# A change to a kernel

A Trainium2 kernel in raw Bass. Each change is traced through the code before it is run; then its result is given, and at the end why.

## The inputs

From the reference program:

~~~python
D_MODEL = 1024
BATCH = 1
SEQ = 1024
DEPTH = 1
CTX_LEN = 256
GRID_W = 64
D_MIX = D_MODEL
RET_HEADS = 4
RET_DK = 64
RET_DV = 128
D_RET_QK = RET_HEADS * RET_DK
D_RET_V = RET_HEADS * RET_DV
FOURIER_GROUPS = 4
FOURIER_CH = 128
D_FOURIER = FOURIER_GROUPS * FOURIER_CH
D_IN = 2 * D_RET_QK + 3 * D_RET_V + D_FOURIER
D_FF = 2816
RET_CHUNK = 128
ROPE_BASE = 10000.0
N_MOD = 9
EPS = 1e-6
kernel_name = "hybrid_retention_fourier_macaron_dit_block"
_drawn_inputs = setup_inputs
def setup_inputs(seed: int = 0) -> dict:
    key = jax.random.key(seed)
    ks = jax.random.split(key, 18)
    f32 = jnp.float32
    nrm = lambda k, shape, s: (jax.random.normal(k, shape, f32) * s)
    gain = lambda k, shape: 1.0 + 0.02 * jax.random.normal(k, shape, f32)
    base_decay = jnp.log(1.0 - 2.0 ** (-5.0 - jnp.arange(RET_HEADS, dtype=f32)))
    ret_log_decay = base_decay[None, None, :] * (1.0 + 0.05 * jax.random.normal(ks[11], (DEPTH, 2, RET_HEADS), f32))
    return {
        "x": nrm(ks[0], (BATCH, SEQ, D_MODEL), 1.0),
        "c": nrm(ks[1], (BATCH, D_MODEL), 1.0),
        "ctx": nrm(ks[2], (BATCH, CTX_LEN, D_MODEL), 1.0),
        "c_ctx": nrm(ks[3], (D_MODEL,), 1.0),
        "w_mod": nrm(ks[4], (DEPTH, D_MODEL, N_MOD * D_MODEL), 0.5 * D_MODEL ** -0.5),
        "b_mod": nrm(ks[5], (DEPTH, N_MOD * D_MODEL), 0.02),
        "norm_ffn1": gain(ks[6], (DEPTH, D_MODEL)),
        "w13_ffn1": nrm(ks[7], (DEPTH, D_MODEL, 2 * D_FF), D_MODEL ** -0.5),
        "w2_ffn1": nrm(ks[8], (DEPTH, D_FF, D_MODEL), D_FF ** -0.5),
        "norm_mix": gain(ks[9], (DEPTH, D_MODEL)),
        "w_in": nrm(ks[10], (DEPTH, D_MODEL, D_IN), D_MODEL ** -0.5),
        "ret_log_decay": ret_log_decay,
        "w_out": nrm(ks[12], (DEPTH, D_MIX, D_MODEL), D_MIX ** -0.5),
        "norm_ffn2": gain(ks[13], (DEPTH, D_MODEL)),
        "w13_ffn2": nrm(ks[14], (DEPTH, D_MODEL, 2 * D_FF), D_MODEL ** -0.5),
        "w2_ffn2": nrm(ks[15], (DEPTH, D_FF, D_MODEL), D_FF ** -0.5),
        "norm_final": gain(ks[16], (D_MODEL,)),
    }
def setup_inputs(seed=0):
    import zlib
    import numpy as np
    out = dict(_drawn_inputs(seed))
    spreads = {}
    factors = {'norm_ffn1': 8.0, 'norm_mix': 32.967, 'norm_ffn2': 22.326, 'norm_final': 8.366}
    for name, (base, spread) in spreads.items():
        noise = np.random.default_rng([zlib.crc32(name.encode()), seed]).standard_normal(out[name].shape)
        drawn = base * np.exp(spread * noise) if base else spread * noise
        out[name] = __import__('jax').numpy.asarray(drawn.astype(out[name].dtype))
    for name, factor in factors.items():
        out[name] = (out[name] * factor).astype(out[name].dtype)
    return out
~~~

## The kernel

This version passes the check below. Parts that the changes do not touch are left out, as marked.

~~~python
from contextlib import ExitStack
import numpy as np
import concourse.bass as bass
from concourse import mybir
from concourse.alu_op_type import AluOpType as ALU
F32 = mybir.dt.float32
F32R = mybir.dt.float32r
ACT = mybir.ActivationFunctionType
P = 128
D = 1024
KT = D // P
SEQ, CTX = 1024, 256
# ... lines 13 to 17 left out
H, DK, DV = 4, 64, 128
FG, FC = 4, 128
CH = 128
NCH, NCC = SEQ // CH, CTX // CH
# ... lines 22 to 24 left out
HALF = 512
NQ = SEQ // 4
UP_UNITS = 6
U_FFN1 = 0
U_MIX = U_FFN1 + UP_UNITS * GROUPS
MIX_GROUPS = (("fu", 4), ("kc", 0), ("vc", 1), ("qk", 0), ("v", 1), ("gf", 2), ("gb", 3))
U_DFT = U_MIX + 4 * len(MIX_GROUPS)
# ... lines 32 to 37 stand in the diff
class Ffn:
    def __init__(self, tag, u0, chunks, gate, with_mods):
        self.tag, self.u0, self.chunks, self.gate, self.with_mods = tag, u0, chunks, gate, with_mods
        self.C = len(chunks)
        self.spans = ((0, 3, 2), (3, NMOD - 2, 1), (NMOD - 2, GROUPS - 1, 0)) if with_mods else ((0, GROUPS - 1, 0),)
class Norm:
    def __init__(self, tag, chunks, shift, scale, gain):
        self.tag, self.chunks, self.shift, self.scale, self.gain = tag, chunks, shift, scale, gain
        C = len(chunks)
        tiles = [(c, m) for m in range(KT) for c in range(C)] if tag == "b" else [(c, m) for c in range(C) for m in range(KT)]
        self.at = {x: n for n, x in enumerate(tiles)}
# ... lines 49 to 71 left out
def build(nc, t):
    ctx = ExitStack()
    with ctx:
        sem = lambda name: ctx.enter_context(nc.semaphore(name))
        slab = ctx.enter_context(nc.sbuf_tensor("slab", [P, 53000], F32))
        base = slab_offset(nc, slab)
        def place(name, words, offset, dtype=F32, shape=None):
            return nc.alloc_sbuf_tensor_at(name, [P, words] if shape is None else [P, *shape], dtype,
                                           offset=base + 4 * offset)
        o = 0
        h_lat = place("h_lat", 0, o, shape=[KT, SEQ]); o += KT * SEQ
        O_HCTX = o
# ... lines 84 to 90 left out
        O_R = o
# ... lines 92 to 99 left out
        def small(name, *shape):
            nonlocal o
            words = int(np.prod(shape))
            x = place(name, 0, o, shape=list(shape)); o += words + (-words) % 8
            return x
        mods = small("mods", NMOD, KT, 2)
        b_mod = small("b_mod", NMOD * KT)
        gains = small("gains", 4, KT)
        cond = small("cond", KT, 2)
        acol = small("acol", 3, KT, 2)
# ... lines 110 to 117 stand in the diff
        rs = small("rs", 2 * H)
        nmr = small("nmr", 2 * H)
        ones = small("ones", P)
        ident = small("ident", P)
        chan = small("chan", 2 * FC)
        O_ROPE = o
        rope = small("rope", NCH, 2, DK // 2)
        rtmp = small("rtmp", 2, 2 * H, DK // 2)
# ... lines 126 to 128 left out
        qk = place("qk", 0, O_R, shape=[NCH, HALF])
        ab_out = place("ab_out", 0, O_R, shape=[4, UNIT])
        kc = place("kc", 0, O_R + 4096, shape=[NCC, H * DK])
        v = place("v", 0, O_R + 4608, shape=[NCH + NCC, HALF])
        ut = place("ut", 0, O_R + 4608, shape=[FG, SEQ])
        gbuf_a = place("gbuf_a", 0, O_R + 9728, shape=[2, HALF])
        gbuf_b = place("gbuf_b", 0, O_HCTX, shape=[4, HALF])
        q = O_X
        ret_hi = place("ret_hi", 0, q, F32R, [H, SEQ]); q += H * SEQ
# ... lines 138 to 154 stand in the diff
        df_lo = place("df_lo", 0, q, F32R, [4, UNIT]); q += 4096
        z_hi = place("z_hi", 0, q, F32R, [4, 2, 2, FC]); q += 2048
        z_lo = place("z_lo", 0, q, F32R, [4, 2, 2, FC]); q += 2048
        assert q <= O_X + 2 * KT * TOK
        four_hi = place("four_hi", 0, O_R, F32R, [FG, SEQ])
        four_lo = place("four_lo", 0, O_R + 4096, F32R, [FG, SEQ])
        abuf = place("abuf", 0, O_R + 8192, shape=[4, 2, 2, FC])
        zf = place("zf", 0, O_HCTX, shape=[4, 2, 2, FC])
        ebuf = place("ebuf", 0, O_ROPE, shape=[2, 2, 2, FC])
        ps = ctx.enter_context(nc.psum_tensor("ps", [P, 8, HALF], F32))
        ab_dram = nc.dram_tensor("ab_dram", (NCH, P, UNIT), F32).ap()
        gate_dram = nc.dram_tensor("gate_dram", (NCH, P, 2, HALF), F32).ap()
        stage_in = [sem(f"stage_in{i}") for i in range(SLOTS)]
        hi_done, lo_done, mix_unit = sem("hi_done"), sem("lo_done"), sem("mix_unit")
        mod_in = [sem(f"mod_in{i}") for i in range(2)]
        mod_mm, mod_ready = sem("mod_mm"), sem("mod_ready")
        gate_ready = sem("gate_ready")
        mod_chain = sem("mod_chain")
        ctx_in, x_in, small_in, cond_ready, ones_set = (sem(n) for n in ("ctx_in", "x_in", "small_in", "cond_ready", "ones_set"))
        pre_in = [sem(f"pre_in{i}") for i in range(4)]
        rope_in = sem("rope_in")
        dve_step, act_prep = sem("dve_step"), sem("act_prep")
        FFN = [Ffn("1", U_FFN1, ALL, 0, True), Ffn("2", U_FFN2, LAT, 1, False)]
        for f in FFN:
            f.up_done, f.silu_done, f.mult_done, f.ghi_done, f.glo_done, f.down_done, f.acc_done = (
                sem(n + f.tag) for n in ("up_done", "silu_done", "mult_done", "ghi_done", "glo_done", "down_done", "acc_done"))
# ... lines 181 to 186 left out
        for tag, chunks, shift, scale, gain in (("a", ALL, 0, 1, 0), ("m", ALL, 3, 4, 1), ("b", LAT, 6, 7, 2), ("f", LAT, None, None, 3)):
# ... lines 188 to 190 left out
            n.total = [place(f"total{c}_{tag}", 0, at, shape=[chunks[c][1]]) for c, at in enumerate(sums)]
            n.scaled = [place(f"scaled{j}_{tag}", 0, at, shape=[HALF]) for j, at in enumerate(scaled)]
            n.sq, n.add, n.stat, n.var, n.root, n.rec, n.t, n.hi, n.lo = (
                sem(s + "_" + tag) for s in ("n_sq", "n_add", "n_stat", "n_var", "n_root", "n_rec", "n_t", "n_hi", "n_lo"))
            NORM[tag] = n
        mix_mm, mix_act, mix_dve = sem("mix_mm"), sem("mix_act"), sem("mix_dve")
        ab_spill = [sem(f"ab_spill{i}") for i in range(4)]
        gate_spill = [sem(f"gate_spill{i}") for i in range(6)]
# ... lines 199 to 206 stand in the diff
            sem(n) for n in ("ab_in", "z_done", "zhi_done", "zlo_done", "f_mm", "fhi_done", "flo_done"))
        out_mm, out_acc = sem("out_mm"), sem("out_acc")
        fin_done, stored = sem("fin_done"), sem("stored")
        block = ctx.enter_context(nc.Block())
# ... lines 211 to 213 left out
        outs = []
# ... lines 215 to 227 left out
        for n, (kind, i, banks, who) in enumerate(outs):
# ... lines 229 to 241 left out
        def _(sp):
            def unit(u, src, more=0):
                s = u % SLOTS
                sp.wait_ge(lo_done, more + (u - SLOTS + 1 + LO_BIAS))
                sp.dma_start(stage[:, s, :], src).then_inc(stage_in[s], 16)
# ... lines 247 to 253 stand in the diff
                sp.dma_start(h_lat[:, m:m + 2, :], t["x"][m:m + 2].rearrange("m p c -> p m c")).then_inc(x_in, 16)
            sp.dma_start(h_ctx[:, :, :], t["ctx"].rearrange("m p c -> p m c")).then_inc(ctx_in, 16)
            for n in range(4):
                sp.dma_start(mod_pre[:, 4 * n:4 * n + 4, :],
                             t["w_mod01"][4 * n:4 * n + 4].rearrange("n p c -> p n c")).then_inc(pre_in[n], 16)
            def mod_row(group, k):
                sp.wait_ge(mod_chain, KT * group + (k + 1))
                sp.dma_start(mod_stage[:, k % 2, :], t["w_mod"][bass.ds(KT * group + k, 1)].rearrange("o p c -> (o p) c"))\
# ... lines 262 to 284 left out
            for g, (name, cols) in enumerate(MIX_GROUPS):
                for u in range(4):
                    unit(U_MIX + 4 * g + u, t["w_in"][cols, u])
                if g == 0:
                    sp.wait_ge(NORM["m"].lo, KT * 3)
                    sp.dma_start(rope[:, :, :, :], t["rope"]).then_inc(rope_in, 16)
# ... lines 291 to 297 stand in the diff
                if i >= 2:
                    sp.wait_ge(y_done, i - 1)
                sp.dma_start(gin[:, i % 2, :, :], gate_dram[i]).then_inc(gate_in[i % 2], 16)
            unit(U_DFT + 3, t["dft"][3])
            for n in range(4):
                sp.wait_ge(ab_spill[n], 16 * 2)
            for g in range(FG):
                if g == 0:
                    sp.wait_ge(y_mm, NCH)
                    sp.wait_ge(ylo_done, NCH)
                else:
                    sp.wait_ge(z_done, g)
# ... lines 310 to 317 left out
            for c in range(2):
                for m in range(KT):
                    sp.wait_ge(fin_done, c * KT + m + 1)
                    sp.dma_start(t["out"][m, :, c * HALF:(c + 1) * HALF], h_lat[:, m, c * HALF:(c + 1) * HALF]).then_inc(stored, 16)
            sp.wait_ge(stored, 16 * 2 * KT)
        @block.tensor
        def _(pe):
            def sum_partitions(n, c):
                size = n.chunks[c][1]
                pe.wait_ge(n.add, n.added[c])
# ... lines 328 to 330 left out
            def mod_tile(w, col):
                for k in range(KT):
                    mm = pe.matmul(col, w[:, k * P:(k + 1) * P], cond[:, k, :], start=(k == 0), stop=(k == KT - 1))
                return mm
            def ffn(f, n, behind):
                C = f.C
                def down(i, c, m):
                    start, size, _ = f.chunks[c]
                    s4, s5 = (ring(f.u0 + u) % SLOTS for u in (4, 5))
                    step = c * KT + m
# ... lines 341 to 350 left out
                    for j, s in enumerate((s4, s5)):
                        mm = mm3(pe, ps[:, b, 0:size], w_hi[:, s, w], w_lo[:, s, w],
                                 g_hi[:, j, start:start + size], g_lo[:, j, start:start + size], j == 0, j == 1)
                    mm.then_inc(f.down_done, 1)
                def body(i, mod, last=False):
                    for u in range(4):
                        s = ring(f.u0 + u) % SLOTS
                        pe.wait_ge(lo_done, UP_UNITS * i + (f.u0 + u + 1 + LO_BIAS))
                        for c, (start, size, _) in enumerate(f.chunks):
# ... lines 360 to 366 left out
                            for k in range(KT):
# ... lines 368 to 370 left out
                                mm = mm3(pe, ps[:, b, 0:size], w_hi[:, s, w], w_lo[:, s, w],
                                         x_hi[:, k, start:start + size], x_lo[:, k, start:start + size], k == 0, k == KT - 1)
                            mm.then_inc(f.up_done, 1)
                    if mod:
                        pe.wait_ge(mod_chain, KT * i + (KT + 2))
                        pe.wait_ge(mod_ready, i + 2)
                        for n_ in range(KT):
                            for which in range(mod):
                                acc = mod_acc_ctx if which else mod_acc_lat
                                mm = pe.matmul(ps[:, 6, 2 * n_ + which:2 * n_ + which + 1], acc[:, n_ * P:(n_ + 1) * P],
# ... lines 381 to 398 left out
            for n in range(2 * KT):
                if n % 4 == 0:
                    pe.wait_ge(pre_in[n // 4], 16)
                mm = mod_tile(mod_pre[:, n, :], ps[:, 4 + n // KT, 2 * (n % KT):2 * (n % KT) + 2])
# ... lines 403 to 413 left out
            for g, (name, _) in enumerate(MIX_GROUPS):
                for u in range(4):
# ... lines 416 to 418 left out
                    for kk in range(2):
# ... lines 420 to 427 left out
                        for n in range(n_out):
# ... lines 429 to 431 left out
                            if name == "fu":
                                fg, c = n // 2, n % 2
                                w = slice(w0 + fg * FC, w0 + (fg + 1) * FC)
                                mm = mm3(pe, ps[:, n, :], w_hi[:, s, w], w_lo[:, s, w],
                                         x_hi[:, k, c * HALF:(c + 1) * HALF], x_lo[:, k, c * HALF:(c + 1) * HALF], k == 0, k == KT - 1)
                            else:
# ... lines 438 to 440 left out
                                mm = mm3(pe, ps[:, bank, 0:w.stop - w.start], x_hi[:, k, tok], x_lo[:, k, tok],
                                         w_hi[:, s, w], w_lo[:, s, w], k == 0, k == KT - 1)
                            if k == KT - 1:
                                mm.then_inc(mix_mm, 1)
                    if u < 3:
                        mm.then_inc(mix_unit, 1)
                if name == "vc":
# ... lines 448 to 450 left out
                    for n in range(NCH):
                        banks_free("ab", n)
                        for fg in range(FG):
                            mm = pe.matmul(ps[:, 4 + 2 * (n % 2) + fg // 2, (fg % 2) * 2 * FC:(fg % 2 + 1) * 2 * FC],
                                           ut[:, fg, n * P:(n + 1) * P], chan[:, :], start=True, stop=True)
# ... lines 456 to 488 stand in the diff
            for i in range(NCH):
                pe.wait_ge(t_act, i + 1)
# ... lines 491 to 516 stand in the diff
            for fg in range(FG):
                pe.wait_ge(zlo_done, fg + 1)
                for s in range(4):
# ... lines 520 to 523 left out
                    for ta in range(4):
                        w = z_hi[:, s, ta // 2, ta % 2, :], z_lo[:, s, ta // 2, ta % 2, :]
                        cols = slice(s * NQ, (s + 1) * NQ)
                        mm = mm3(pe, ps[:, b, 0:NQ], *w, df_hi[:, ta, cols], df_lo[:, ta, cols], ta == 0, ta == 3)
                    mm.then_inc(f_mm, 1)
            pe.wait_ge(flo_done, 4 * FG)
            for m in range(KT):
# ... lines 531 to 533 left out
                for c in range(2):
# ... lines 535 to 538 left out
                    for k in range(KT):
                        xh, xl = (ret_hi[:, k, cols], ret_lo[:, k, cols]) if k < H else (four_hi[:, k - H, cols], four_lo[:, k - H, cols])
                        w = slice(k * P, (k + 1) * P)
                        mm = mm3(pe, ps[:, n % 4, :], w_hi[:, s, w], w_lo[:, s, w], xh, xl, k == 0, k == KT - 1)
                    mm.then_inc(out_mm, 1)
# ... lines 544 to 547 left out
        def _(act):
# ... lines 549 to 553 left out
            def square(n, c, m):
                if m == 0:
                    dst = n.total[c][:, :]
                else:
# ... lines 558 to 560 left out
                    dst = n.square[r % 2][:, 0:n.chunks[c][1]]
# ... lines 562 to 609 left out
                with act.Fori(0, GROUPS - 1) as i:
                    body(i, False)
                body(GROUPS - 1, True)
# ... lines 613 to 619 stand in the diff
            n = NORM["a"]
            act.wait_ge(x_in, 16 * KT // 2)
            for c in range(2):
# ... lines 623 to 635 left out
            def copy_out(kind, i):
                mm, who, _, _ = order[kind, i]
                if who != "a":
                    return
                act.wait_ge(mix_mm, mm)
                if kind == "fu":
                    act.activation(ut[:, i // 2, (i % 2) * HALF:(i % 2 + 1) * HALF], ps[:, i, :], ACT.Copy).then_inc(mix_act, 1)
                elif kind == "kc":
                    act.activation(kc[:, i, :], ps[:, i, 0:H * DK], ACT.Copy, scale=DK ** -0.5).then_inc(mix_act, 1)
                elif kind == "vc":
                    act.activation(v[:, NCH + i, :], ps[:, 2 + i, :], ACT.Copy).then_inc(mix_act, 1)
                elif kind == "ab":
# ... lines 648 to 650 left out
                    act.activation(ab_out[:, i % 4, :].rearrange("p (b c) -> p b c", b=2), ps[:, b:b + 2, :], ACT.Copy).then_inc(mix_act, 1)
                    act.wait_ge(mix_act, order[kind, i][2])
                    act.dma_start(ab_dram[i], ab_out[:, i % 4, :]).then_inc(ab_spill[i % 4], 16)
                elif kind == "qk":
# ... lines 655 to 658 left out
                    act.activation(qk[:, i, H * DK:HALF], ps[:, i, H * DK:HALF], ACT.Copy, scale=DK ** -0.5).then_inc(mix_act, 1)
                elif kind == "v":
                    act.activation(v[:, i, :], ps[:, i, :], ACT.Copy).then_inc(mix_act, 1)
                else:
                    n = i + (NCH if kind == "gb" else 0)
                    if n >= 6:
                        act.wait_ge(gate_spill[n % 6], 16 * (n // 6))
                    gb = gbuf_a[:, n % 6, :] if n % 6 < 2 else gbuf_b[:, n % 6 - 2, :]
                    act.activation(gb, ps[:, i, :], ACT.Silu).then_inc(mix_act, 1)
                    act.wait_ge(mix_act, order[kind, i][2])
                    act.dma_start(gate_dram[i, :, n // NCH, :], gb).then_inc(gate_spill[n % 6], 16)
            for g, (name, _) in enumerate(MIX_GROUPS):
# ... lines 671 to 678 left out
                if U + 3 < U_DFT:
                    act.wait_ge(mix_mm, order[name, n_out - 1][0])
                    hi(U + 3)
# ... lines 682 to 725 stand in the diff
                hi(U_DFT + u, dst=df_hi[:, u, :])
            for u in range(3):
                hi(U_OUT + u)
            for fg in range(FG):
# ... lines 730 to 732 left out
                act.activation(z_hi[:, :, :, :, :], zf[:, :, :, :, :], ACT.Copy).then_inc(zhi_done, 1)
                for s in range(4):
                    n = 4 * fg + s
                    act.wait_ge(f_mm, n + 1)
                    act.activation(four_hi[:, fg, s:SEQ:4], ps[:, n % 8, 0:NQ], ACT.Copy).then_inc(fhi_done, 1)
# ... lines 738 to 751 left out
        def _(pool):
            pool.memset(ones[:, :], 1.0).then_inc(ones_set, 1)
            def lo(u, i=None, dst=None, src=None):
# ... lines 755 to 758 left out
                pool.tensor_tensor(b, stage[:, s, :], a.bitcast(F32), ALU.subtract).then_inc(lo_done, 1)
            def add_square(n, c, m):
# ... lines 761 to 764 left out
                if r:
                    pool.wait_ge(n.add, r)
                pool.tensor_tensor(n.total[c][:, :], n.total[c][:, :], n.square[r % 2][:, 0:n.chunks[c][1]], ALU.add).then_inc(n.add, 1)
# ... lines 768 to 782 left out
                    add_square(NORM["a"], c, m)
            for u in range(SLOTS):
                lo(u)
# ... lines 786 to 791 stand in the diff
                lo(U_OUT + u)
            for fg in range(FG):
                pool.wait_ge(zhi_done, fg + 1)
                pool.tensor_tensor(z_lo[:, :, :, :, :].rearrange("p a b c d -> p (a b c d)"),
                                   zf[:, :, :, :, :].rearrange("p a b c d -> p (a b c d)"),
                                   z_hi[:, :, :, :, :].bitcast(F32).rearrange("p a b c d -> p (a b c d)"), ALU.subtract).then_inc(zlo_done, 1)
# ... lines 798 to 803 left out
        def _(dve):
            steps = [0]
            def step(ins):
                steps[0] += 1
                ins.then_inc(dve_step, 1)
                dve.wait_ge(dve_step, steps[0])
# ... lines 810 to 851 left out
            def ffn(f, behind):
# ... lines 853 to 873 left out
                def body(i, mod, last=False):
# ... lines 875 to 896 left out
                    if mod:
# ... lines 898 to 900 left out
                        dve.tensor_scalar(ghalf[:, 0, :, :], mods[:, 2, :, :], 0.5, None, ALU.mult).then_inc(gate_ready, 1)
# ... lines 902 to 921 left out
            dve.memset(rtmp[:, 0, 0, 1:2], 0.0).then_inc(mod_chain, 2)
            dve.memset(rtmp[:, 0, 0, 2:3], 0.0).then_inc(FFN[0].acc_done, 2 * 3)
            dve.memset(rtmp[:, 0, 0, 3:4], 0.0).then_inc(FFN[1].acc_done, 2 * 2)
# ... lines 925 to 933 stand in the diff
                rsqrt(n, c)
            for i in range(2):
                dve.wait_ge(mod_mm, i + 1)
# ... lines 937 to 943 left out
            def copy_out(kind, i):
                mm, who, _, _ = order[kind, i]
                if who != "d":
                    return
                dve.wait_ge(mix_mm, mm)
                if kind == "fu":
                    dve.tensor_copy(ut[:, i // 2, (i % 2) * HALF:(i % 2 + 1) * HALF], ps[:, i, :]).then_inc(mix_dve, 1)
                elif kind == "vc":
                    dve.tensor_copy(v[:, NCH + i, :], ps[:, 2 + i, :]).then_inc(mix_dve, 1)
                elif kind == "qk":
# ... lines 954 to 957 left out
                    dve.tensor_scalar(qk[:, i, H * DK:HALF], ps[:, i, H * DK:HALF], DK ** -0.5, None, ALU.mult).then_inc(mix_dve, 1)
                elif kind == "v":
                    dve.tensor_copy(v[:, i, :], ps[:, i, :]).then_inc(mix_dve, 1)
            def rotate(i):
# ... lines 962 to 971 left out
                dve.tensor_tensor(heads[:, :, 1, :], heads[:, :, 1, :], rtmp[:, 1, :, :], ALU.add).then_inc(rope_done, 1)
                dve.wait_ge(rope_done, i + 1)
            for g, (name, _) in enumerate(MIX_GROUPS):
                if name in ("gf", "gb"):
                    continue
                for i in range(NCC if name in ("kc", "vc") else 8):
                    copy_out(name, i)
                if name == "qk":
# ... lines 980 to 1041 stand in the diff
                step(a)
                dve.tensor_scalar(rs[:, :], mv[:, :, 1], EPS, None, ALU.add).then_inc(var_done, 1)
# ... lines 1044 to 1059 stand in the diff
                step(dve.tensor_tensor(ebuf[:, :, :, :, :].rearrange("p j t a c -> p (j t a c)"), x02, x13, ALU.add))
                step(dve.tensor_tensor(x13, x02, x13, ALU.subtract))
                if fg:
                    dve.wait_ge(zlo_done, fg)
                e0, e1, d0, d1 = ebuf[:, 0, :, :, :], ebuf[:, 1, :, :, :], abuf[:, 2, :, :, :], abuf[:, 3, :, :, :]
                flat = lambda a: a.rearrange("p t a c -> p (t a c)")
                dve.tensor_tensor(flat(zf[:, 0, :, :, :]), flat(e0), flat(e1), ALU.add)
                dve.tensor_tensor(flat(zf[:, 2, :, :, :]), flat(e0), flat(e1), ALU.subtract)
# ... lines 1068 to 1070 left out
                dve.tensor_tensor(zf[:, 3, :, 1, :], d0[:, :, 1, :], d1[:, :, 0, :], ALU.subtract).then_inc(z_done, 1)
# ... lines 1072 to 1081 left out
            for m in range(KT):
                for c in range(2):
# ... lines 1084 to 1086 left out
                    dve.scalar_tensor_tensor(hh, ps[:, n % 4, :], mods[:, 5, m, 0:1], hh, ALU.mult, ALU.add).then_inc(out_acc, 1)
# ... lines 1088 to 1095 left out
def constants():
    f = np.float32
    pos = np.arange(CH, dtype=np.float64)
    n_freq = DK // 4
    inv = (f(10000.0) ** (-np.arange(n_freq, dtype=f) / f(n_freq))).astype(f)
    tok = np.arange(SEQ)
# ... lines 1102 to 1110 stand in the diff
    k = 4 * np.arange(NQ)[None, None, :] + np.arange(4)[None, :, None]
    a = 2 * np.pi * (n * k % SEQ) / SEQ
    dft = np.stack([np.cos(a), -np.sin(a)], 0).reshape(2, 2, P, 4 * NQ).transpose(1, 0, 2, 3).reshape(4, P, 4 * NQ)
# ... lines 1114 to 1122 stand in the diff
           norm_ffn2, w13_ffn2, w2_ffn2, norm_final):
    import concourse.bacc as bacc
    from concourse.bass_utils import run_bass_kernel_spmd
    A = lambda a: np.asarray(a)
    tiles = lambda a: A(a).reshape(KT, P, -1)
    columns = lambda a: A(a).reshape(-1, P).T
# ... lines 1129 to 1152 left out
~~~

## The check

Each version is built for the chip and then run in the instruction-level simulator with its race detector on. The run must end, and the outputs must be finite and agree with the reference within bounds. A version can fail by a data race, a semaphore race, a deadlock, NaN or inf, wrong values, a read of memory that it has not written, or a refusal by the build. The simulator fills memory that was never written with NaN and refuses most reads of bytes that still belong to an earlier tile.

## Change 1, to the kernel above

~~~diff
--- before.py
+++ after.py
@@ -32,6 +32,7 @@
 U_OUT = U_DFT + 4
 U_FFN2 = U_OUT + KT
 U_END = U_FFN2 + UP_UNITS * GROUPS
+STATES = tuple(range(NCC)) + tuple(NCC + c for j in range(NCH // 2) for c in (j, NCH - 1 - j))
 LO_BIAS = SLOTS
 def ring(u):
     return u if u < U_DFT else u - 4
@@ -110,8 +111,8 @@
         atmp = small("atmp", KT, 2)
         ghalf = small("ghalf", 2, KT, 2)
         lg = small("lg", 2, H)
-        pvec = small("pvec", 2, 2)
-        zx = small("zx", 2, 2, H)
+        pvec = small("pvec", 2)
+        zeta = small("zeta", 2, H)
         dcs = small("dcs", H)
         stats = small("stats", 2 * H, 6)
         mv = small("mv", 2 * H, 2)
@@ -138,17 +139,18 @@
         ret_lo = place("ret_lo", 0, q, F32R, [H, SEQ]); q += H * SEQ
         O_TMP = q
         ust = place("ust", 0, q, shape=[NCH + NCC, H * DV]); q += (NCH + NCC) * H * DV
-        qx = place("qx", 0, q, shape=[H, P]); q += 512
-        qT = place("qT", 0, q, shape=[H, CH]); q += 512
-        kT = place("kT", 0, q, shape=[H, CH]); q += 512
+        qq = place("qq", 0, q, shape=[H, 2, DK]); q += 512
         qxT = place("qxT", 0, q, shape=[2, H, CH]); q += 1024
+        xiT = place("xiT", 0, q, shape=[H, CH]); q += 512
         pr = place("pr", 0, q, shape=[2, H, CH])
-        dmask = place("dmask", 0, q, shape=[2, 2, CH]); q += 1024
-        on = place("on", 0, q, shape=[2, H, DV])
-        kz = place("kz", 0, q, shape=[2, H, P]); q += 1024
+        masks = place("masks", 0, q, shape=[5, CH]); q += 1024
+        on = place("on", 0, q, shape=[2, 2, H, DV])
+        kz = place("kz", 0, q, shape=[2, H, P]); q += 2048
         gin = place("gin", 0, q, shape=[2, 2, HALF]); q += 2048
-        y = place("y", 0, q, shape=[H, DV]); q += 512
         assert q <= O_X + 2 * KT * TOK
+        qT = place("qT", 0, O_HCTX, shape=[H, CH])
+        kT = place("kT", 0, O_HCTX + 512, shape=[2, CH])
+        y = place("y", 0, O_HCTX + 768, shape=[2, H, DV])
         dm = place("dm", 0, O_R + 9728, shape=[2, H, CH])
         q = O_TMP
         df_hi = place("df_hi", 0, q, F32R, [4, UNIT]); q += 4096
@@ -199,8 +201,9 @@
         rope_done = sem("rope_done")
         mask_in, dm_exp, dm_done = sem("mask_in"), sem("dm_exp"), sem("dm_done")
         kz_done, u_mm, u_ev, rec_done = sem("kz_done"), sem("u_mm"), sem("u_ev"), sem("rec_done")
-        qx_done, t_mm, t_act, t_dve = sem("qx_done"), sem("t_mm"), sem("t_act"), sem("t_dve")
+        qq_done, t_mm, t_act, t_dve = sem("qq_done"), sem("t_mm"), sem("t_act"), sem("t_dve")
         s_mm, p_done, o_mm, var_done, root_done, rs_done = (sem(n) for n in ("s_mm", "p_done", "o_mm", "var_done", "root_done", "rs_done"))
+        xi_done, gated = sem("xi_done"), sem("gated")
         on_done, y_done, y_mm, yhi_done, ylo_done = (sem(n) for n in ("on_done", "y_done", "y_mm", "yhi_done", "ylo_done"))
         gate_in = [sem(f"gate_in{i}") for i in range(2)]
         ab_in, z_done, zhi_done, zlo_done, f_mm, fhi_done, flo_done = (
@@ -247,7 +250,7 @@
             sp.dma_start(cond[:, :, :], t["cond"]).then_inc(small_in, 16)
             sp.dma_start(b_mod[:, :], t["b_mod"]).then_inc(small_in, 16)
             sp.dma_start(gains[:, :, :], t["gains"]).then_inc(small_in, 16)
-            for dst, name in ((ident[:, :], "ident"), (chan[:, :], "chan"), (pvec[:, :, :], "pvec")):
+            for dst, name in ((ident[:, :], "ident"), (chan[:, :], "chan"), (pvec[:, :], "pvec")):
                 sp.dma_start(dst, t[name]).then_inc(small_in, 16)
             sp.dma_start(lg[:, :, :], t["lg"]).then_inc(small_in, 16)
             for m in range(0, KT, 2):
@@ -291,7 +294,7 @@
             for u in range(3):
                 unit(U_DFT + u, t["dft"][u])
             sp.wait_ge(mix_mm, len(outs))
-            sp.dma_start(dmask[:, :, :, :], t["dmask"]).then_inc(mask_in, 16)
+            sp.dma_start(masks[:, :], t["masks"]).then_inc(mask_in, 16)
             for n in range(6):
                 sp.wait_ge(gate_spill[n], 16 * len(range(n, 2 * NCH, 6)))
             for i in range(NCH):
@@ -456,33 +459,31 @@
                         mm.then_inc(mix_mm, 1)
             pe.wait_ge(mix_act, MIX_A)
             pe.wait_ge(mix_dve, MIX_D)
-            for st in range(NCC + NCH):
-                pe.wait_ge(kz_done, st + 1)
-                if st >= 2:
-                    pe.wait_ge(u_ev, st - 1)
+            for n, st in enumerate(STATES):
+                pe.wait_ge(kz_done, n + 1)
+                if n >= 2:
+                    pe.wait_ge(u_ev, n - 1)
                 for hd in range(H):
-                    mm = pe.matmul(ps[:, st % 2, hd * DV:(hd + 1) * DV], kz[:, st % 2, hd, :],
+                    mm = pe.matmul(ps[:, 4 + n % 2, hd * DV:(hd + 1) * DV], kz[:, n % 2, hd, :],
                                    v[:, (NCH + st) if st < NCC else st - NCC, hd * DV:(hd + 1) * DV], start=True, stop=True)
                 mm.then_inc(u_mm, 1)
-            pe.wait_ge(u_ev, NCC + NCH)
             def turn(i):
-                pe.wait_ge(qx_done, i + 1)
+                pe.wait_ge(qq_done, i + 1)
                 if i:
                     pe.wait_ge(t_act, i)
                     pe.wait_ge(t_dve, i)
                 for hd in range(H):
-                    pe.transpose(ps[0:DK, 0, hd * CH:(hd + 1) * CH], qk[:, i, hd * DK:(hd + 1) * DK], ident[:, :])
-                for hd in range(H):
-                    pe.transpose(ps[0:DK, 1, hd * CH:(hd + 1) * CH], qk[:, i, (H + hd) * DK:(H + hd + 1) * DK], ident[:, :])
-                for hd in range(H):
-                    mm = pe.transpose(ps[:, 2, hd * CH:(hd + 1) * CH], qx[:, hd, :], ident[:, :])
+                    pe.transpose(ps[:, 0, hd * CH:(hd + 1) * CH], qq[:, hd, :, :].rearrange("p s c -> p (s c)"), ident[:, :])
+                for pair in range(H // 2):
+                    k = slice(H * DK + pair * P, H * DK + (pair + 1) * P)
+                    mm = pe.transpose(ps[:, 1, pair * CH:(pair + 1) * CH], qk[:, i, k], ident[:, :])
                 mm.then_inc(t_mm, 1)
             def turn_y(i):
                 pe.wait_ge(y_done, i + 1)
                 if i:
                     pe.wait_ge(ylo_done, i)
                 for hd in range(H):
-                    mm = pe.transpose(ps[:, 6, hd * DV:(hd + 1) * DV], y[:, hd, :], ident[:, :])
+                    mm = pe.transpose(ps[:, 3, hd * DV:(hd + 1) * DV], y[:, i % 2, hd, :], ident[:, :])
                 mm.then_inc(y_mm, 1)
             pe.wait_ge(rope_done, NCH)
             turn(0)
@@ -491,26 +492,28 @@
                 if i:
                     pe.wait_ge(p_done, i)
                 for hd in range(H):
-                    mm = pe.matmul(ps[:, 3, hd * CH:(hd + 1) * CH], kT[0:DK, hd, :], qT[0:DK, hd, :], start=True, stop=True)
+                    rows = slice((hd % 2) * DK, (hd % 2 + 1) * DK)
+                    mm = pe.matmul(ps[:, 2, hd * CH:(hd + 1) * CH], kT[rows, hd // 2, :], qT[rows, hd, :], start=True, stop=True)
                 mm.then_inc(s_mm, 1)
                 if i < NCH - 1:
                     turn(i + 1)
                 pe.wait_ge(p_done, i + 1)
                 pe.wait_ge(t_dve, i + 1)
-                if i:
-                    pe.wait_ge(on_done, i)
-                else:
+                if i >= 2:
+                    pe.wait_ge(on_done, i - 1)
+                elif i == 0:
                     pe.wait_ge(rec_done, NCH)
                 for d in range(2):
                     rows = slice(d * DK, (d + 1) * DK)
                     prev = 1 + (i if d == 0 else NCH - 1 - i)
                     for hd in range(H):
-                        o_ = ps[:, 4 + d, hd * DV:(hd + 1) * DV]
+                        o_ = ps[:, 4 + 2 * (i % 2) + d, hd * DV:(hd + 1) * DV]
                         pe.matmul(o_, pr[:, d, hd, :], v[:, i, hd * DV:(hd + 1) * DV], start=True, stop=False)
                         mm = pe.matmul(o_, qxT[rows, i % 2, hd, :], ust[rows, prev, hd * DV:(hd + 1) * DV], start=False, stop=True)
                 mm.then_inc(o_mm, 1)
-                if i:
-                    turn_y(i - 1)
+                if i >= 2:
+                    turn_y(i - 2)
+            turn_y(NCH - 2)
             turn_y(NCH - 1)
             pe.wait_ge(lo_done, U_DFT + 4 + LO_BIAS)
             pe.wait_ge(ylo_done, NCH)
@@ -613,7 +616,7 @@
             act.wait_ge(small_in, 16 * 7)
             act.activation(cond[:, :, :], cond[:, :, :], ACT.Silu).then_inc(cond_ready, 1)
             act.wait_ge(dve_step, 1)
-            act.activation(zx[:, :, :, :], zx[:, :, :, :], ACT.Exp).then_inc(act_prep, 1)
+            act.activation(zeta[:, :, :], zeta[:, :, :], ACT.Exp).then_inc(act_prep, 1)
             for d in range(2):
                 rows = slice(d * DK, (d + 1) * DK)
                 act.activation(dcs[rows, :], lg[rows, d, :], ACT.Exp, scale=float(CH)).then_inc(act_prep, 1)
@@ -682,44 +685,51 @@
                 if name == "vc":
                     for i in range(NCH):
                         copy_out("ab", i)
-            act.wait_ge(mask_in, 16)
-            act.wait_ge(gate_spill[0], 16 * len(range(0, 2 * NCH, 6)))
-            act.wait_ge(gate_spill[1], 16 * len(range(1, 2 * NCH, 6)))
-            for d in range(2):
-                for hd in range(H):
-                    act.activation(dm[:, d, hd, :], dmask[:, 0, d, :], ACT.Exp, scale=lg[:, d, hd:hd + 1]).then_inc(dm_exp, 1)
-            for st in range(NCC + NCH):
+            for n, st in enumerate(STATES):
                 fw = st
                 bw = NCC - 1 - st if st < NCC else NCC + NCH - 1 - (st - NCC)
-                act.wait_ge(u_mm, st + 1)
-                act.activation(ust[0:DK, fw, :], ps[0:DK, st % 2, :], ACT.Copy)
-                act.activation(ust[DK:P, bw, :], ps[DK:P, st % 2, :], ACT.Copy).then_inc(u_ev, 1)
+                act.wait_ge(u_mm, n + 1)
+                act.activation(ust[0:DK, fw, :], ps[0:DK, 4 + n % 2, :], ACT.Copy)
+                act.activation(ust[DK:P, bw, :], ps[DK:P, 4 + n % 2, :], ACT.Copy).then_inc(u_ev, 1)
+                if n == 1:
+                    act.wait_ge(mask_in, 16)
+                    for n_ in range(6):
+                        act.wait_ge(gate_spill[n_], 16 * len(range(n_, 2 * NCH, 6)))
+                if n >= 2:
+                    d, hd = divmod(n - 2, H)
+                    act.activation(dm[:, d, hd, :], masks[:, d, :], ACT.Exp, scale=lg[:, d, hd:hd + 1]).then_inc(dm_exp, 1)
+            for d in range(2):
+                rows = slice(d * DK, (d + 1) * DK)
+                for hd in range(H):
+                    act.activation(xiT[rows, hd, :], masks[rows, 4, :], ACT.Exp, scale=lg[rows, d, hd:hd + 1]).then_inc(xi_done, 1)
             def turned(i):
                 act.wait_ge(t_mm, i + 1)
-                act.activation(qT[0:DK, :, :], ps[0:DK, 0, :].rearrange("p (h c) -> p h c", h=H), ACT.Copy)
-                act.activation(kT[0:DK, :, :], ps[0:DK, 1, :].rearrange("p (h c) -> p h c", h=H), ACT.Copy).then_inc(t_act, 1)
-            def y_hi(i):
-                act.wait_ge(y_mm, i + 1)
-                act.activation(ret_hi[:, :, i * CH:(i + 1) * CH], ps[:, 6, :].rearrange("p (h c) -> p h c", h=H), ACT.Copy)\
-                    .then_inc(yhi_done, 1)
-            turned(0)
-            for i in range(NCH):
-                if i < NCH - 1:
-                    turned(i + 1)
+                act.activation(qT[:, :, :], ps[:, 0, :].rearrange("p (h c) -> p h c", h=H), ACT.Copy)
+                act.activation(kT[:, :, :], ps[:, 1, 0:2 * CH].rearrange("p (h c) -> p h c", h=2), ACT.Copy).then_inc(t_act, 1)
+            def normalise(i):
                 act.wait_ge(var_done, i + 1)
                 act.activation(rs[:, :], rs[:, :], ACT.Sqrt).then_inc(root_done, 1)
-                if i:
-                    y_hi(i - 1)
                 act.wait_ge(rs_done, i + 1)
-                if i:
-                    act.wait_ge(y_done, i)
+                if i >= 2:
+                    act.wait_ge(y_done, i - 1)
                 for d in range(2):
                     for hd in range(H):
                         n = d * H + hd
-                        a = act.activation(on[:, d, hd, :], ps[:, 4 + d, hd * DV:(hd + 1) * DV], ACT.Identity,
+                        a = act.activation(on[:, i % 2, d, hd, :], ps[:, 4 + 2 * (i % 2) + d, hd * DV:(hd + 1) * DV], ACT.Identity,
                                            scale=rs[:, n:n + 1], bias=nmr[:, n:n + 1])
                 a.then_inc(on_done, 1)
-            y_hi(NCH - 1)
+            def y_hi(i):
+                act.wait_ge(y_mm, i + 1)
+                act.activation(ret_hi[:, :, i * CH:(i + 1) * CH], ps[:, 3, :].rearrange("p (h c) -> p h c", h=H), ACT.Copy)\
+                    .then_inc(yhi_done, 1)
+            turned(0)
+            for i in range(NCH + 2):
+                if i < NCH - 1:
+                    turned(i + 1)
+                if 1 <= i <= NCH:
+                    normalise(i - 1)
+                if i >= 2:
+                    y_hi(i - 2)
             act.wait_ge(ylo_done, NCH)
             act.wait_ge(rec_done, NCH)
             for u in range(4):
@@ -786,6 +796,29 @@
             ffn(FFN[0], NORM["m"])
             for u in range(U_MIX + SLOTS, U_DFT):
                 lo(u)
+            def twice(i):
+                if i:
+                    pool.wait_ge(t_mm, i)
+                q_ = qk[:, i, 0:H * DK].rearrange("p (h c) -> p h c", h=H)
+                pool.tensor_copy(qq[:, :, 0, :], q_)
+                pool.tensor_copy(qq[:, :, 1, :], q_).then_inc(qq_done, 1)
+            def gate(i):
+                pool.wait_ge(on_done, i + 1)
+                pool.wait_ge(gate_in[i % 2], 16 * (i // 2 + 1))
+                o2 = on[:, i % 2, :, :, :].rearrange("p d h c -> p d (h c)")
+                pool.tensor_tensor(o2, o2, gin[:, i % 2, :, :], ALU.mult).then_inc(gated, 1)
+                pool.wait_ge(gated, i + 1)
+                if i >= 2:
+                    pool.wait_ge(y_mm, i - 1)
+                pool.tensor_tensor(y[:, i % 2, :, :], on[:, i % 2, 0, :, :], on[:, i % 2, 1, :, :], ALU.add).then_inc(y_done, 1)
+            pool.wait_ge(rope_done, NCH)
+            pool.wait_ge(mix_mm, len(outs))
+            twice(0)
+            twice(1)
+            for i in range(NCH):
+                if i < NCH - 2:
+                    twice(i + 2)
+                gate(i)
             for u in range(4):
                 lo(U_DFT + u, dst=df_lo[:, u, :], src=df_hi[:, u, :])
             for u in range(3):
@@ -925,9 +958,8 @@
             dve.memset(rtmp[:, 0, 0, 4:5], 0.0).then_inc(FFN[0].glo_done, 3)
             dve.memset(rtmp[:, 0, 0, 5:6], 0.0).then_inc(FFN[1].glo_done, 2)
             dve.wait_ge(small_in, 16 * 7)
-            for kind in range(2):
-                for d in range(2):
-                    zz = dve.tensor_scalar(zx[:, kind, d, :], lg[:, d, :], pvec[:, kind, d:d + 1], None, ALU.mult)
+            for d in range(2):
+                zz = dve.tensor_scalar(zeta[:, d, :], lg[:, d, :], pvec[:, d:d + 1], None, ALU.mult)
             step(zz)
             n = NORM["a"]
             for c in range(3):
@@ -980,62 +1012,50 @@
                     dve.wait_ge(rope_in, 16)
                     for i in range(NCH):
                         rotate(i)
-            dve.wait_ge(mask_in, 16)
-            for d in range(2):
-                dve.wait_ge(dm_exp, H * (d + 1))
-                dve.tensor_tensor(dm[:, d, :, :], dm[:, d, :, :], dmask[:, 1, d, :].unsqueeze(1).to_broadcast([P, H, CH]), ALU.mult)\
-                    .then_inc(dm_done, 1)
             dve.wait_ge(act_prep, 3)
             dve.wait_ge(mix_act, MIX_A)
-            for st in range(NCC + NCH):
-                k = (kc[:, st, :] if st < NCC else qk[:, st - NCC, H * DK:HALF]).rearrange("p (h c) -> p h c", h=H)
-                if st >= 2:
-                    dve.wait_ge(u_mm, st - 1)
-                for d in range(2):
-                    kk = dve.tensor_tensor(kz[:, st % 2, :, d * DK:(d + 1) * DK], k,
-                                           zx[:, 0, d, :].unsqueeze(2).to_broadcast([P, H, DK]), ALU.mult)
-                kk.then_inc(kz_done, 1)
-            dve.wait_ge(u_ev, NCC + NCH)
-            for j in range(NCH):
+            dve.wait_ge(mix_mm, len(outs))
+            def state(j):
                 if j:
                     dve.wait_ge(rec_done, j)
                 for hd in range(H):
                     e = slice(hd * DV, (hd + 1) * DV)
                     a = dve.scalar_tensor_tensor(ust[:, j + 1, e], ust[:, j, e], dcs[:, hd:hd + 1], ust[:, j + 1, e], ALU.mult, ALU.add)
                 a.then_inc(rec_done, 1)
-            def decayed_q(i):
-                qq = qk[:, i, 0:H * DK].rearrange("p (h c) -> p h c", h=H)
-                if i:
-                    dve.wait_ge(t_mm, i)
+            for n, st in enumerate(STATES):
+                k = (kc[:, st, :] if st < NCC else qk[:, st - NCC, H * DK:HALF]).rearrange("p (h c) -> p h c", h=H)
+                if n >= 2:
+                    dve.wait_ge(u_mm, n - 1)
                 for d in range(2):
-                    a = dve.tensor_tensor(qx[:, :, d * DK:(d + 1) * DK], qq, zx[:, 1, d, :].unsqueeze(2).to_broadcast([P, H, DK]), ALU.mult)
-                a.then_inc(qx_done, 1)
+                    kk = dve.tensor_tensor(kz[:, n % 2, :, d * DK:(d + 1) * DK], k,
+                                           zeta[:, d, :].unsqueeze(2).to_broadcast([P, H, DK]), ALU.mult)
+                kk.then_inc(kz_done, 1)
+            for d in range(2):
+                dve.wait_ge(dm_exp, H * (d + 1))
+                dve.tensor_tensor(dm[:, d, :, :], dm[:, d, :, :], masks[:, 2 + d, :].unsqueeze(1).to_broadcast([P, H, CH]), ALU.mult)\
+                    .then_inc(dm_done, 1)
+            dve.wait_ge(u_ev, NCC + NCH)
+            for j in range(NCH):
+                state(j)
             def turned(i):
                 dve.wait_ge(t_mm, i + 1)
-                dve.tensor_copy(qxT[:, i % 2, :, :], ps[:, 2, :].rearrange("p (h c) -> p h c", h=H)).then_inc(t_dve, 1)
-            def y_lo(i):
-                dve.wait_ge(yhi_done, i + 1)
-                cc = slice(i * CH, (i + 1) * CH)
-                dve.tensor_tensor(ret_lo[:, :, cc], ps[:, 6, :].rearrange("p (h c) -> p h c", h=H), ret_hi[:, :, cc].bitcast(F32), ALU.subtract)\
-                    .then_inc(ylo_done, 1)
-            dve.wait_ge(dm_done, 2)
-            decayed_q(0)
-            turned(0)
-            for i in range(NCH):
+                if i >= 2:
+                    dve.wait_ge(o_mm, i - 1)
+                dve.tensor_tensor(qxT[:, i % 2, :, :], ps[:, 0, :].rearrange("p (h c) -> p h c", h=H), xiT[:, :, :], ALU.mult)\
+                    .then_inc(t_dve, 1)
+            def decayed(i):
                 dve.wait_ge(s_mm, i + 1)
                 if i:
                     dve.wait_ge(o_mm, i)
                 for d in range(2):
-                    a = dve.tensor_tensor(pr[:, d, :, :], ps[:, 3, :].rearrange("p (h c) -> p h c", h=H), dm[:, d, :, :], ALU.mult)
+                    a = dve.tensor_tensor(pr[:, d, :, :], ps[:, 2, :].rearrange("p (h c) -> p h c", h=H), dm[:, d, :, :], ALU.mult)
                 a.then_inc(p_done, 1)
-                if i < NCH - 1:
-                    decayed_q(i + 1)
-                    turned(i + 1)
+            def moments(i):
                 dve.wait_ge(o_mm, i + 1)
                 if i:
                     dve.wait_ge(on_done, i)
                 for n in range(2 * H):
-                    a = dve.bn_stats(stats[:, n, :], ps[:, 4 + n // H, (n % H) * DV:(n % H + 1) * DV])
+                    a = dve.bn_stats(stats[:, n, :], ps[:, 4 + 2 * (i % 2) + n // H, (n % H) * DV:(n % H + 1) * DV])
                 step(a)
                 for n in range(2 * H):
                     a = dve.bn_aggr(mv[:, n, :], stats[:, n, :])
@@ -1044,16 +1064,23 @@
                 dve.wait_ge(root_done, i + 1)
                 step(dve.reciprocal(rs[:, :], rs[:, :]))
                 dve.scalar_tensor_tensor(nmr[:, :], mv[:, :, 0], -1.0, rs[:, :], ALU.mult, ALU.mult).then_inc(rs_done, 1)
-                if i:
-                    y_lo(i - 1)
-                dve.wait_ge(on_done, i + 1)
-                dve.wait_ge(gate_in[i % 2], 16 * (i // 2 + 1))
-                o2 = on[:, :, :, :].rearrange("p d h c -> p d (h c)")
-                step(dve.tensor_tensor(o2, o2, gin[:, i % 2, :, :], ALU.mult))
-                if i:
-                    dve.wait_ge(y_mm, i)
-                dve.tensor_tensor(y[:, :, :], on[:, 0, :, :], on[:, 1, :, :], ALU.add).then_inc(y_done, 1)
-            y_lo(NCH - 1)
+            def y_lo(i):
+                dve.wait_ge(yhi_done, i + 1)
+                cc = slice(i * CH, (i + 1) * CH)
+                dve.tensor_tensor(ret_lo[:, :, cc], ps[:, 3, :].rearrange("p (h c) -> p h c", h=H), ret_hi[:, :, cc].bitcast(F32), ALU.subtract)\
+                    .then_inc(ylo_done, 1)
+            dve.wait_ge(dm_done, 2)
+            dve.wait_ge(xi_done, 2 * H)
+            turned(0)
+            for i in range(NCH + 3):
+                if i < NCH:
+                    decayed(i)
+                if i < NCH - 1:
+                    turned(i + 1)
+                if i >= 3:
+                    y_lo(i - 3)
+                if 1 <= i <= NCH:
+                    moments(i - 1)
             def butterflies(fg):
                 dve.wait_ge(ab_in, 16 * (fg + 1))
                 x02, x13 = abuf[:, 0:2, :, :, :].rearrange("p j t a c -> p (j t a c)"), abuf[:, 2:4, :, :, :].rearrange("p j t a c -> p (j t a c)")
@@ -1102,9 +1129,9 @@
     ang = np.concatenate([(tok // 64).astype(f)[:, None] * inv, (tok % 64).astype(f)[:, None] * inv], axis=-1).astype(np.float64)
     rope = np.stack([np.cos(ang), np.sin(ang)], 1).astype(f)
     diff = pos[None, :] - pos[:, None]
-    dmask = np.stack([np.stack([np.maximum(diff, 0), np.maximum(-diff, 0)]),
-                      np.stack([diff >= 0, diff <= 0])]).astype(f)
-    pvec = np.stack([np.stack([CH - 1 - pos, pos]), np.stack([pos + 1, CH - pos])]).astype(f)
+    xi = np.concatenate([np.tile(pos + 1, (DK, 1)), np.tile(CH - pos, (DK, 1))])
+    masks = np.stack([np.maximum(diff, 0), np.maximum(-diff, 0), diff >= 0, diff <= 0, xi], 1).astype(f)
+    pvec = np.stack([CH - 1 - pos, pos], 1).astype(f)
     a = 2 * np.pi * np.outer(np.arange(FC), np.arange(FC)) / FC
     chan = np.concatenate([np.cos(a), np.sin(a)], 1) / np.sqrt(SEQ * FC)
     n = np.arange(NQ)[:, None, None]
@@ -1114,9 +1141,9 @@
     return {
         "ident": np.eye(P, dtype=f),
         "chan": chan.astype(f),
-        "pvec": np.ascontiguousarray(pvec.transpose(2, 0, 1)),
+        "pvec": pvec,
         "rope": np.ascontiguousarray(rope.reshape(NCH, P, 2, DK // 2).transpose(1, 0, 2, 3)),
-        "dmask": np.ascontiguousarray(dmask.transpose(2, 0, 1, 3)),
+        "masks": masks,
         "dft": np.ascontiguousarray(dft.astype(f)),
     }
 def kernel(x, c, ctx, c_ctx, w_mod, b_mod, norm_ffn1, w13_ffn1, w2_ffn1, norm_mix, w_in, ret_log_decay, w_out,
~~~

### Trace

1. Hunks, in order.
   - `STATES` gives a new order for the ten state updates.
   - `pvec` becomes [P,2], and `zx` becomes `zeta` [P,2,H].
   - In the temporary area `qx`, `qT`, `kT`, `dmask` and `y` make way for `qq`, `xiT` and `masks` (5 rows under `pr`). `on` is doubled over `kz`. `qT`, `kT` and `y` move to `O_HCTX`.
   - Semaphores `qq_done`, `xi_done` and `gated` are added.
   - SP loads `masks` instead of `dmask`.
   - PE: states use banks 4/5, turns 0/1, scores 2, y 3, outputs 4 to 7. `turn_y` lags by two.
   - ACT: mask exponentials are interleaved with states, `xiT` is made, and `normalise` and `y_hi` are staggered.
   - Pool: `twice` and `gate` are new.
   - DVE: `turned` multiplies by `xiT`. `decayed`, `moments` and `y_lo` are staggered.
   - Constants are re-laid.

2. Space. From `O_TMP`: 5120+512+1024+512+1024+2048+2048 = 12288 words. The old sum was 5120+3·512+1024+1024+1024+2048+512 = 12288. The assert sees the same number. At `O_HCTX`, 512+256+1024 = 1792 words, within the 2048 that `gbuf_b` takes there.

3. Can an overlay be hit early?
   - `pr` lies on `masks`. ACT's last read of `masks` is the `xiT` exponential, 8 increments, and DVE has `dve.wait_ge(xi_done, 2 * H)` before `decayed(0)`. DVE's own reads end at `dm_done` 2.
   - `on` lies on `kz`. `normalise(0)` follows `o_mm` 1, later in PE order than every `kz` read.
   - `qT`, `kT` and `y` lie on `gbuf_b`. ACT waits for all six `gate_spill` totals at n == 1, before `turned(0)`. `y` comes after `on_done`, hence after that wait.
   - `dm` lies on `gbuf_a`, behind the same wait.
   - `zf` later reuses `O_HCTX`. SP's g == 0 load waits for `y_mm` and `ylo_done` 8, and `butterflies` waits for that load.

4. The area also held the normalised activations, read by the mix matmuls. The removed DVE wait on `mask_in` once covered `kz`. DVE now has `dve.wait_ge(mix_mm, len(outs))` before the state loop. Pool has the same wait before `twice(0)`, and SP has it before `masks`.

5. States. `STATES` = 0,1,2,9,3,8,4,7,5,6, each once. `kz[n % 2]` is rewritten after `u_mm` n-1, and bank 4+n%2 after `u_ev` n-1. The removed PE wait on `u_ev` 10 is replaced for banks 4/5 by `rec_done` 8 at i == 0, since DVE waits for `u_ev` 10 before `state(0)`. Banks 0 to 3 and 6/7 were drained by `MIX_A` and `MIX_D`. `dm_exp` increments at n = 2..9 give d,hd = 0,0..1,3, total 8, matching waits 4 and 8.

6. Values.
   - `masks` columns are max(diff,0), max(-diff,0), two comparisons, then `xi`. The readers use 0/1, 2+d and 4.
   - `xi` rows 0:64 hold pos+1 and rows 64:128 hold CH-pos, the old `pvec[:, 1, d]` along the free axis. With `lg[rows, d, hd]` the product equals the old decayed query.
   - `pvec` columns CH-1-pos and pos match the old kind 0.
   - `qq` transposed puts the query in both halves. The `kT` pair slice 256+128·pair puts even heads in rows 0:64 and odd heads in 64:128. `rows` and `hd // 2` pick the matching ones.

7. PE/ACT/DVE order in the main loop.
   - i=0: scores, `turn(1)` after `t_act` 1 and `t_dve` 1, outputs in 4/5.
   - i=1: outputs in 6/7.
   - i=2: outputs in 4/5 need `on_done` 1, which implies `moments(0)` has read them.
   - `qT` is overwritten by `turned(i+1)` after `t_mm` i+2. Those transposes follow the scores of i, and matmuls complete in program order.
   - `qxT[i % 2]` is rewritten after `o_mm` i-1, and `pr` after `o_mm` i.

8. Pool. `twice(i)` waits for `t_mm` i, so `turn(i-1)` has read `qq`. Its RAW source `qk` is behind `rope_done` 8. Each core takes its share in order, so `qq_done` on the second copy covers the first. In `gate`, the in-place product is followed by `gated` i+1. `y[i % 2]` waits for `y_mm` i-1, and `on[i % 2]` waits for `y_done` i-1 on ACT. `gin` is reloaded at `y_done` i-1. Operands are SBUF only, legal for GpSimd.

9. Deadlock?
   - PE i=2 `turn(3)` needs `qq_done` 4, that is `twice(3)` after `gate(0)`, which needs `on_done` 1. That comes from ACT trip 1 and DVE trip 1, which need from PE only `s_mm` 2, `o_mm` 1 and `t_mm` 3.
   - PE i=3: `turn(4)` needs `gate(1)`, `on_done` 2, `moments(1)` in DVE trip 2, `o_mm` 2. `turn_y(1)` needs `ylo_done` 1: DVE trip 3 passes `s_mm` 4 and `t_mm` 5, both earlier in PE trip 3, and `yhi_done` 1 from ACT trip 2.
   - Tail: `turn_y(6)` needs `ylo_done` 6 (DVE trip 8, `yhi_done` 6, ACT trip 7, `y_mm` 6 from PE trip 7). `turn_y(7)` needs `y_lo(6)` in trip 9 and `y_done` 8. `y_lo(7)` is trip 10 and `y_hi(7)` ACT trip 9. All are served.

10. Bank sharing: does any pair touch one bank unordered? ACT's `qT` copy and DVE's `qxT` product both read `ps[:, 0, :]`, both released by `t_mm` i+1, with no wait between them. The old code read banks 0/1 and 2 apart. The Trainium skill's PSUM page says that ScalarE-read against VectorE-read in one bank × quadrant collides on silicon. No write is involved, so no byte depends on their order. Whether the check counts two reads is not settled by a printed line.

11. Scores now alternate row groups 0:64 and 64:128 into disjoint columns of bank 2, with no wait. The same page warns that different row tiles writing one bank × quadrant can collide. The bytes are disjoint and one queue issues them. Again this is a physical hazard and no byte-level race. The outputs keep rows 0:64 and 64:128 in separate banks.

12. `stats`, `mv`, `rs` and `nmr` are single. `moments(i)` waits for `on_done` i before writing them. Bank 3 is guarded by `ylo_done` i in `turn_y`, and `y_lo` is ordered by `yhi_done`.

13. Weighing. Layout, values, counts and the wait graph all close. The two bank-sharing places are real silicon hazards. The read/read pair in bank 0 is the riskier, and only the PE's later waits on `t_act` and `t_dve` bound it. A check built on conflicting bytes would accept both; one modelling bank ports would report B. The forecast leans to a pass, with a bank conflict as the main alternative.

Verdict before the run: it passes the check (chance of passing: 62 in 100).

### Result

The version failed with a data race.

~~~text
PsumBankConflict: PSUM bank conflict (core 0): PE WRITE(ps) and the earlier PE WRITE(ps) both use PSUM bank 2, partitions 0-31, and nothing orders them: the earlier instruction is PE instruction #6101 and engine PE is only synchronized with PE instructions through #6100. PSUM collision: two Tensor Engine matmuls from different row tiles (stationary operands at SBUF partitions 0 and 64, tiling mode 64x128) write the same PSUM bank quadrant (partitions 0-127 and 0-127) without ordering. The PE array runs different row tiles of one tiling mode concurrently; on trn2 this is NRT error 1004 (PSUM_COLLISION) at 4 or more fp32 columns per matmul and silently wrong sums at 1-2 columns.
Prior Instruction I-4314 :  PE Matmult wait:S[t_act]>=1 out=[dt.float32@ps_set+1024:[[4096, 128], [1, 128]]] in=[dt.float32@qT_106_set:[[512, 64], [1, 128]], dt.float32@kT_107_set:[[256, 64], [1, 128]]] start_tensor_calc=True stop_tensor_calc=True tile_size=(64, 128) tile_position=(0, 0) 
Current Instruction I-4315 :  PE Matmult out=[dt.float32@ps_set+1152:[[4096, 128], [1, 128]]] in=[dt.float32@qT_106_set+32896:[[512, 64], [1, 128]], dt.float32@kT_107_set+16384:[[256, 64], [1, 128]]] start_tensor_calc=True stop_tensor_calc=True tile_size=(64, 128) tile_position=(64, 0) 
~~~

## Trying a fix

Step 11 found it: the message's I-4314 and I-4315 are scores of heads 0 and 1, at `tile_position` (0, 0) and (64, 0), both in bank 2. A completion wait must part the row tiles. Step 10's bank 0 reads need an order too.

~~~diff
--- before.py
+++ after.py
@@ -204,5 +204,5 @@
         qq_done, t_mm, t_act, t_dve = sem("qq_done"), sem("t_mm"), sem("t_act"), sem("t_dve")
         s_mm, p_done, o_mm, var_done, root_done, rs_done = (sem(n) for n in ("s_mm", "p_done", "o_mm", "var_done", "root_done", "rs_done"))
-        xi_done, gated = sem("xi_done"), sem("gated")
+        xi_done, gated, s_even = sem("xi_done"), sem("gated"), sem("s_even")
         on_done, y_done, y_mm, yhi_done, ylo_done = (sem(n) for n in ("on_done", "y_done", "y_mm", "yhi_done", "ylo_done"))
         gate_in = [sem(f"gate_in{i}") for i in range(2)]
@@ -492,7 +492,11 @@
                 if i:
                     pe.wait_ge(p_done, i)
-                for hd in range(H):
-                    rows = slice((hd % 2) * DK, (hd % 2 + 1) * DK)
-                    mm = pe.matmul(ps[:, 2, hd * CH:(hd + 1) * CH], kT[rows, hd // 2, :], qT[rows, hd, :], start=True, stop=True)
+                for half in range(2):
+                    rows = slice(half * DK, (half + 1) * DK)
+                    for hd in range(half, H, 2):
+                        mm = pe.matmul(ps[:, 2, hd * CH:(hd + 1) * CH], kT[rows, hd // 2, :], qT[rows, hd, :], start=True, stop=True)
+                    if half == 0:
+                        mm.then_inc(s_even, 1)
+                        pe.wait_ge(s_even, i + 1)
                 mm.then_inc(s_mm, 1)
                 if i < NCH - 1:
@@ -1042,4 +1046,5 @@
                 if i >= 2:
                     dve.wait_ge(o_mm, i - 1)
+                dve.wait_ge(t_act, i + 1)
                 dve.tensor_tensor(qxT[:, i % 2, :, :], ps[:, 0, :].rearrange("p (h c) -> p h c", h=H), xiT[:, :, :], ALU.mult)\
                     .then_inc(t_dve, 1)
~~~

Heads 0 and 2 complete before heads 1 and 3 start, and `p_done` orders the next chunk behind `s_mm`. DVE reads bank 0 only after ACT's copies, whose `t_act` needs only `t_mm` and earlier ACT trips, so no cycle appears. Values and space are unchanged and one semaphore is added. The remaining risk is a later fault, perhaps in left-out lines or between tiling modes, that this first stop hid. Chance of passing: 82 in 100.

The patched version passed the check.

The run confirms that the patched version passes as a whole; it was not run on a chip. The patch cures the fault: the `s_even` wait parts the row tiles and keeps the paired `kT` layout. It gives up the overlap of even and odd heads. The bank 0 wait was not tested alone. It also holds DVE behind ACT's `kT` copy from bank 1; an increment on the `qT` copy would be enough.

## Why change 1 failed

The PSUM page of the Trainium skill decides the case: different row tiles may not write one bank × quadrant at the same time, and software has to order them. Disjoint columns and queue order do not.

Before the change, each score took `kT[0:DK, hd, :]` and `qT[0:DK, hd, :]`, so the stationary operands all sat in one row tile.

A chip would be harmed: at 128 fp32 columns per matmul, the page's measurement gives error 1004. This kernel on a chip: not run.

The trace in hindsight. Step 11 reached the exact place and then closed it with "The bytes are disjoint and one queue issues them". It assumed that the check orders by bytes and by queue. The check reports a PSUM bank conflict between row tiles as a failure in its own right. The pair recurs in every chunk with no wait between the two row tiles, and the page measures it as an error, so step 13 had no ground for ranking it below the bank 0 pair.

Step 7 used in-order matmul completion, which is sound for reusing `qT` but gives no cover against row-tile collisions.

Step 10's pair is a real hazard by the PSUM page: ACT and DVE both read `ps[:, 0, :]` after `t_mm`, unordered. The step's "no byte depends on their order" is false on a chip, because the page measures wrong data in colliding reads. The failing run stopped before it could show how the check treats that pair, and the patched version orders it, so the check's view of it stays untested.

To carry over. When matmuls of less than full height and of one tiling mode take their operands from different row groups, such as SBUF partitions 0 and 64, check that no two row tiles write one PSUM bank × quadrant without a completion wait or an explicit drain between them. Separate banks avoid the collision too. Disjoint columns and the shared PE queue do not order them.
